# A change to a kernel

A Trainium2 kernel in Tile. Each change is traced through the code before it is run; then its result is given, and at the end why.

## The inputs

From the reference program:

~~~python
D_MODEL = 1024
BATCH = 1
SEQ = 512
DEPTH = 1
CHUNK = 64
LEFT_CHUNKS = 8
BAND = (LEFT_CHUNKS + 1) * CHUNK
N_HEADS = 8
HEAD_DIM = 64
D_ATTN = N_HEADS * HEAD_DIM
REL_CLIP = 128
D_CONV = 512
CONV_WIDTH = 31
N_BRANCH = 2
D_IN = 3 * D_ATTN + 2 * D_CONV + N_BRANCH * D_MODEL
D_FF = 2816
EPS = 1e-6
kernel_name = "hybrid_chunked_attn_conformer_conv_macaron"
_drawn_inputs = setup_inputs
def setup_inputs(seed: int = 0) -> dict:
    key = jax.random.key(seed)
    ks = jax.random.split(key, 32)
    L, D = DEPTH, D_MODEL
    def w(k, shape, fan_in):
        return jax.random.normal(k, shape, jnp.float32) * (fan_in ** -0.5)
    def gain(k, shape):
        return 1.0 + 0.05 * jax.random.normal(k, shape, jnp.float32)
    def small(k, shape, s=0.02):
        return s * jax.random.normal(k, shape, jnp.float32)
    return {
        "x": jax.random.normal(ks[0], (BATCH, SEQ, D), jnp.float32),
        "ffn1_norm_pre": gain(ks[1], (L, D)),
        "ffn1_w_gate": w(ks[2], (L, D, D_FF), D),
        "ffn1_w_up": w(ks[3], (L, D, D_FF), D),
        "ffn1_w_down": w(ks[4], (L, D_FF, D), D_FF),
        "ffn1_norm_post": gain(ks[5], (L, D)),
        "mix_norm_pre": gain(ks[6], (L, D)),
        "w_in": w(ks[7], (L, D, D_IN), D),
        "gate_bias": small(ks[8], (L, N_BRANCH * D), 0.1),
        "rel_table": small(ks[9], (L, N_HEADS, 2 * REL_CLIP + 1), 0.5),
        "w_attn_out": w(ks[10], (L, D_ATTN, D), D_ATTN),
        "conv_glu_bias": small(ks[11], (L, 2 * D_CONV)),
        "conv_dw_w": w(ks[12], (L, CONV_WIDTH, 1, D_CONV), CONV_WIDTH),
        "conv_dw_b": small(ks[13], (L, D_CONV)),
        "conv_ln_g": gain(ks[14], (L, D_CONV)),
        "conv_ln_b": small(ks[15], (L, D_CONV)),
        "conv_w_out": w(ks[16], (L, D_CONV, D), D_CONV),
        "w_out": w(ks[17], (L, D, D), D),
        "mix_norm_post": gain(ks[18], (L, D)),
        "ffn2_norm_pre": gain(ks[19], (L, D)),
        "ffn2_w_gate": w(ks[20], (L, D, D_FF), D),
        "ffn2_w_up": w(ks[21], (L, D, D_FF), D),
        "ffn2_w_down": w(ks[22], (L, D_FF, D), D_FF),
        "ffn2_norm_post": gain(ks[23], (L, D)),
    }
def setup_inputs(seed=0):
    import zlib
    import numpy as np
    out = dict(_drawn_inputs(seed))
    spreads = {}
    factors = {'conv_glu_bias': 3.653, 'conv_ln_b': 4.016, 'ffn2_norm_post': 3.676}
    for name, (base, spread) in spreads.items():
        noise = np.random.default_rng([zlib.crc32(name.encode()), seed]).standard_normal(out[name].shape)
        drawn = base * np.exp(spread * noise) if base else spread * noise
        out[name] = __import__('jax').numpy.asarray(drawn.astype(out[name].dtype))
    for name, factor in factors.items():
        out[name] = (out[name] * factor).astype(out[name].dtype)
    return out
~~~

## The kernel

This version passes the check below.

~~~python
from contextlib import ExitStack
import concourse.bass as bass
import concourse.tile as tile
from concourse import mybir
from concourse.masks import make_identity
from concourse._compat import with_exitstack
F32 = mybir.dt.float32
F32R = mybir.dt.float32r
AF = mybir.ActivationFunctionType
ALU = mybir.AluOpType
P = 128
S = 512
D = 1024
NT = S // P
KD = D // P
FF = 2816
NF = FF // P
H = 8
DH = 64
DC = 512
NC = DC // P
CW = 31
CLIP = 128
TAB = 2 * CLIP + 1
TABP = 640
EPS = 1e-6
C_GATE = 0
C_GLU = C_GATE + 16
C_DWW = C_GLU + 8
C_DWB = C_DWW + NC * CW
C_LNG = C_DWB + NC
C_LNB = C_LNG + NC
C_ALL = C_LNB + NC
TAIL = 4
HEAD = 4
AHEAD = 3
HALF = S // 2
@with_exitstack
def kernel_body(
    ctx: ExitStack,
    tc: tile.TileContext,
    x: bass.AP,
    gains: bass.AP,
    chan: bass.AP,
    rel: bass.AP,
    w1: bass.AP,
    wm: bass.AP,
    w2: bass.AP,
    out: bass.AP,
):
    nc = tc.nc
    ALLP = slice(None)
    const = ctx.enter_context(tc.tile_pool(name="const", bufs=1))
    gpool = ctx.enter_context(tc.tile_pool(name="gpool", bufs=2))
    raws = ctx.enter_context(tc.tile_pool(name="raws", bufs=3))
    ring = ctx.enter_context(tc.tile_pool(name="ring", bufs=6))
    upool = ctx.enter_context(tc.tile_pool(name="upool", bufs=1))
    tmps = ctx.enter_context(tc.tile_pool(name="tmps", bufs=3))
    stat = ctx.enter_context(tc.tile_pool(name="stat", bufs=8))
    psum = ctx.enter_context(tc.tile_pool(name="psum", bufs=4, space=bass.MemoryType.PSUM))
    dram = ctx.enter_context(tc.tile_pool(name="dram", bufs=1, space=bass.MemoryType.DRAM))
    def banks():
        return psum.tile([P, 2, 512], F32, name="ps")
    def wide():
        return tmps.tile([P, D], F32, name="xn")
    def split(hi, lo, src):
        nc.scalar.copy(out=hi, in_=src)
        nc.vector.tensor_tensor(out=lo, in0=src, in1=hi.bitcast(F32), op=ALU.subtract)
    blocks = [w[i] for w in (w1, wm, w2) for i in range(w.shape[0])]
    ready = []
    def weight():
        while blocks and len(ready) <= AHEAD:
            raw = raws.tile([P, 1024], F32, name="raw")
            nc.sync.dma_start(out=raw, in_=blocks.pop(0))
            pair = (ring.tile([P, 1024], F32R, name="whi"), ring.tile([P, 1024], F32R, name="wlo"))
            split(pair[0], pair[1], raw)
            ready.append(pair)
        return ready.pop(0)
    def part(pair, *idx):
        return pair[0][idx], pair[1][idx]
    def mm3(ps, a, b, start, stop):
        nc.tensor.matmul(ps, a[0], b[0], start=start, stop=False)
        nc.tensor.matmul(ps, a[0], b[1], start=False, stop=False)
        nc.tensor.matmul(ps, a[1], b[0], start=False, stop=stop)
    def gain(i):
        g = gpool.tile([P, D], F32, name="gain")
        nc.scalar.dma_start(out=g, in_=gains[i, :].partition_broadcast(P))
        return g
    def rstd_of(src, scale, junk):
        ss = stat.tile([P, 1], F32, name="ss")
        nc.scalar.activation(out=junk, in_=src, func=AF.Square, accum_out=ss)
        ms = stat.tile([P, 1], F32, name="ms")
        nc.gpsimd.tensor_scalar(ms, ss, scale / D, scale * EPS, op0=ALU.mult, op1=ALU.add)
        r = stat.tile([P, 1], F32, name="rstd")
        nc.gpsimd.tensor_tensor(r, ms, mhalf, op=ALU.pow)
        return r
    def norm(t, g):
        xn = wide()
        r = rstd_of(h[:, t, :], 1.0, xn)
        nc.vector.scalar_tensor_tensor(xn, h[:, t, :], r, g, op0=ALU.mult, op1=ALU.mult)
        return xn
    def turn(t, xn, u):
        ps = banks()
        for k in range(KD):
            nc.tensor.transpose(ps[:, k // 4, (k % 4) * P:(k % 4 + 1) * P], xn[:, k * P:(k + 1) * P], ident)
        ts = slice(t * P, (t + 1) * P)
        split(u[0][:, :, ts], u[1][:, :, ts], ps.rearrange("p b (k c) -> p (b k) c", c=P))
    def add_normed(t, y, g, scale):
        tmp = wide()
        r = rstd_of(y, scale, tmp)
        nc.vector.scalar_tensor_tensor(tmp, y, r, g, op0=ALU.mult, op1=ALU.mult)
        nc.vector.tensor_tensor(out=h[:, t, :], in0=h[:, t, :], in1=tmp, op=ALU.add)
    def new_u():
        return (upool.tile([P, KD, S], F32R, name="uh"), upool.tile([P, KD, S], F32R, name="ul"))
    def columns(w, u, ps, lo=0, hi=S, ks=range(KD)):
        for k in ks:
            mm3(ps[:, lo:hi], part(w, ALLP, slice(k * P, (k + 1) * P)),
                part(u, ALLP, k, slice(lo, hi)), k == 0, k == KD - 1)
    def rows(w, act, k, acc, t, start, stop):
        a = part(act, ALLP, k, slice(t * P, (t + 1) * P))
        for i, (ai, bi) in enumerate(((0, 0), (0, 1), (1, 0))):
            for n in range(2):
                nc.tensor.matmul(acc[:, n, :], a[ai], w[bi][:, n * 512:(n + 1) * 512],
                                 start=start and i == 0, stop=stop and i == 2)
    def row_product(n, act, done, turned):
        accs = [banks() for _ in range(NT)]
        for k in range(n - TAIL):
            w = weight()
            for t in range(NT):
                rows(w, act, k, accs[t], t, k == 0, False)
        ws = [weight() for _ in range(TAIL)]
        for t in range(NT):
            for i, w in enumerate(ws):
                k = n - TAIL + i
                rows(w, act, k, accs[t], t, k == 0, k == n - 1)
            done(t, accs[t].rearrange("p b c -> p (b c)"))
            if t >= 2:
                turned(t - 2)
    h = const.tile([P, NT, D], F32, name="h")
    g_pre = gain(0)
    for t in range(NT):
        nc.sync.dma_start(out=h[:, t, :], in_=x[t * P:(t + 1) * P, :])
    ident = const.tile([P, P], F32, name="ident")
    make_identity(nc, ident)
    mhalf = const.tile([P, 1], F32, name="mhalf")
    nc.vector.memset(mhalf, -0.5)
    def ffn(u, rest, done, turned):
        with tc.tile_pool(name="ffn_h", bufs=1) as hp:
            ht = (hp.tile([P, NF, S], F32R, name="hth"), hp.tile([P, NF, S], F32R, name="htl"))
            def hidden(j, ps):
                sh = wide()
                nc.scalar.activation(out=sh[:, 0:S], in_=ps[:, 0, :], func=AF.Silu)
                nc.vector.tensor_tensor(out=sh[:, S:], in0=sh[:, 0:S], in1=ps[:, 1, :], op=ALU.mult)
                split(ht[0][:, j, :], ht[1][:, j, :], sh[:, S:])
            ws = [weight() for _ in range(HEAD)]
            pss = [banks() for _ in range(HEAD // 2)]
            for lo in (0, HALF):
                for i, w in enumerate(ws):
                    columns(w, u, pss[i // 2][:, i % 2, :], lo, lo + HALF)
                if lo == 0:
                    rest()
            for j, ps in enumerate(pss):
                hidden(j, ps)
            for j in range(HEAD // 2, NF):
                ps = banks()
                for i in range(2):
                    columns(weight(), u, ps[:, i, :])
                hidden(j, ps)
            row_product(NF, ht, done, turned)
    xns = {}
    u1 = new_u()
    for t in range(NT):
        xns[t] = norm(t, g_pre)
        if t < 2:
            turn(t, xns[t], u1)
    g_post = gain(1)
    g_mix = gain(2)
    um = []
    ch = const.tile([P, C_ALL], F32, name="ch")
    nc.scalar.dma_start(out=ch, in_=chan)
    tab = wide()
    nc.scalar.dma_start(out=tab[0:H, 0:TAB], in_=rel)
    nc.vector.tensor_scalar(tab[0:H, 0:TAB], tab[0:H, 0:TAB], -1.0, None, op0=ALU.mult)
    nc.vector.tensor_copy(out=tab[0:H, TAB:TABP], in_=tab[0:H, TAB - 1:TAB].broadcast_to([H, TABP - TAB]))
    tab_d = dram.tile([H, TABP], F32, name="tab_d")
    nc.scalar.dma_start(out=tab_d, in_=tab[0:H, 0:TABP])
    def rest1():
        for t in (2, 3):
            turn(t, xns[t], u1)
    def done1(t, y):
        add_normed(t, y, g_post, 4.0)
        xns[t] = norm(t, g_mix)
    def turned1(t):
        if not um:
            um.append(new_u())
        turn(t, xns[t], um[0])
    ffn(u1, rest1, done1, turned1)
    um = um[0]
    with tc.tile_pool(name="mix", bufs=1) as mix:
        att = (mix.tile([P, NC, S], F32R, name="atth"), mix.tile([P, NC, S], F32R, name="attl"))
        acc = mix.tile([P, NC, S], F32, name="acc")
        cs = {}
        sgs = {}
        taps = []
        def conv(j):
            def tap(w):
                wc = ch[:, C_DWW + j * CW + w:C_DWW + j * CW + w + 1]
                if w == 0:
                    nc.vector.tensor_scalar(acc[:, j, :], cs[j][:, 0:S], wc, ch[:, C_DWB + j:C_DWB + j + 1],
                                            op0=ALU.mult, op1=ALU.add)
                else:
                    nc.vector.scalar_tensor_tensor(acc[:, j, :], cs[j][:, w:w + S], wc, acc[:, j, :],
                                                   op0=ALU.mult, op1=ALU.add)
            taps.extend((tap, w) for w in range(CW))
        def conv_steps(n):
            for _ in range(min(n, len(taps))):
                f, w = taps.pop(0)
                f(w)
        def gates(j, ps):
            sg = sgs[j] = wide() if j not in (2, 3) else gpool.tile([P, D], F32, name="gain")
            for i in range(2):
                c0 = C_GATE + 8 * i + j
                nc.scalar.activation(out=sg[:, i * S:(i + 1) * S], in_=ps[:, i, :], func=AF.Sigmoid,
                                     bias=ch[:, c0:c0 + 1])
        with tc.tile_pool(name="attn", bufs=1) as ap, tc.tile_pool(name="attn2", bufs=2) as ap2:
            vs = (ap.tile([P, NT, 512], F32R, name="vh"), ap.tile([P, NT, 512], F32R, name="vl"))
            def glu(j, ps):
                c = cs[j] = mix.tile([P, CW - 1 + S], F32, name="c", bufs=NC)
                nc.vector.memset(c[:, 0:CW - 1], 0.0)
                sb = ap2.tile([P, S], F32, name="s", bufs=4)
                c0 = C_GLU + j
                nc.scalar.activation(out=sb, in_=ps[:, 1, :], func=AF.Sigmoid, bias=ch[:, c0 + NC:c0 + NC + 1])
                nc.vector.scalar_tensor_tensor(c[:, CW - 1:], ps[:, 0, :], ch[:, c0:c0 + 1], sb,
                                               op0=ALU.add, op1=ALU.mult)
                conv(j)
            wv = [weight() for _ in range(4)]
            wab = [weight() for _ in range(2)]
            def values(b):
                ps = banks()
                for i in range(2):
                    t = 2 * b + i
                    for k in range(KD):
                        mm3(ps[:, i, :], part(um, ALLP, k, slice(t * P, (t + 1) * P)),
                            part(wv[k // 2], ALLP, slice((k % 2) * 512, (k % 2 + 1) * 512)), k == 0, k == KD - 1)
                split(vs[0][:, 2 * b:2 * b + 2, :], vs[1][:, 2 * b:2 * b + 2, :], ps)
            values(0)
            ps = banks()
            for i in range(2):
                columns(wab[i], um, ps[:, i, :], 0, HALF)
            for t in (2, 3):
                turn(t, xns[t], um)
            values(1)
            for i in range(2):
                columns(wab[i], um, ps[:, i, :], HALF, S)
            glu(0, ps)
            for j in range(1, NC):
                ps = banks()
                for i in range(2):
                    columns(weight(), um, ps[:, i, :])
                glu(j, ps)
                conv_steps(13)
            def queries_keys(ps):
                q = (ap.tile([P, S], F32R, name="qh"), ap.tile([P, S], F32R, name="ql"))
                nc.scalar.mul(out=q[0], in_=ps[:, 0, :], mul=-(DH ** -0.5))
                nc.vector.scalar_tensor_tensor(q[1], ps[:, 0, :], -(DH ** -0.5), q[0].bitcast(F32),
                                               op0=ALU.mult, op1=ALU.subtract)
                kk = (ap.tile([P, S], F32R, name="kh"), ap.tile([P, S], F32R, name="kl"))
                split(kk[0], kk[1], ps[:, 1, :])
                return q, kk
            def positions(hd):
                bias = ap2.tile([P, S], F32, name="bias")
                nc.scalar.dma_start(out=bias, in_=bass.AP(
                    tensor=tab_d.tensor, offset=tab_d.offset + hd * TABP + 1, ap=[[1, P], [1, S]]))
                nc.vector.memset(bias[0:64, 0:64], 1e30)
                return bias
            def softmax(sc, n, bias):
                s = ap2.tile([P, S], F32, name="s", bufs=4)
                mx = stat.tile([P, 1], F32, name="mx")
                nc.vector.tensor_tensor_reduce(s[:, 0:n], sc, bias[:, 0:n][:, ::-1], 1.0, 3e38,
                                               op0=ALU.add, op1=ALU.min, accum_out=mx)
                sm = stat.tile([P, 1], F32, name="sm")
                nc.scalar.activation(out=s[:, 0:n], in_=s[:, 0:n], func=AF.Exp, bias=mx, scale=-1.0, accum_out=sm)
                ri = stat.tile([P, 1], F32, name="ri")
                nc.vector.reciprocal(ri, sm)
                nc.vector.tensor_scalar(s[:, 0:n], s[:, 0:n], ri, None, op0=ALU.mult)
                return s
            def pieces(pick):
                ps = banks()
                for i in range(2):
                    w = weight()
                    for ks in (range(0, KD // 2), range(KD // 2, KD)):
                        columns(w, um, ps[:, i, :], ks=ks)
                        if i == 1 and ks.start:
                            pick(ps)
                        yield
            got = {}
            for _ in pieces(lambda ps: got.update(qk=queries_keys(ps))):
                pass
            bias = positions(0)
            def attend(hd, pv, fill):
                e = hd % 2
                rs = slice(e * DH, (e + 1) * DH)
                q, kk = got["qk"]
                ss = []
                for b in range(2):
                    sc = banks()
                    for tq in (2 * b, 2 * b + 1):
                        n = (tq + 1) * P
                        mm3(sc[:, tq % 2, 0:n], part(q, rs, slice(tq * P, n)), part(kk, rs, slice(0, n)), True, True)
                        ss.append(softmax(sc[:, tq % 2, 0:n], n, bias_of[hd]))
                if hd + 1 < H:
                    bias_of[hd + 1] = positions(hd + 1)
                pv()
                next(fill, None)
                next(fill, None)
                pt = (ap.tile([P, 3, S], F32R, name="pth"), ap.tile([P, 3, S], F32R, name="ptl"))
                for b in range(2):
                    tp = banks()
                    for tq in (2 * b, 2 * b + 1):
                        for tk in range(tq + 1):
                            nc.tensor.transpose(tp[:, tq % 2, tk * P:(tk + 1) * P], ss[tq][:, tk * P:(tk + 1) * P], ident)
                        n = min(tq + 1, 3)
                        qs = slice(tq * P, (tq + 1) * P)
                        split(pt[0][:, 0:n, qs], pt[1][:, 0:n, qs],
                              tp[:, tq % 2, 0:n * P].rearrange("p (k c) -> p k c", c=P))
                    if b == 1:
                        split(pt[0][:, 1, 0:P], pt[1][:, 1, 0:P], tp[:, 1, 3 * P:])
                    next(fill, None)
                def products():
                    po = banks()
                    for tk in range(NT):
                        r, c0, c1 = (tk, tk * P, S) if tk < 3 else (1, 0, P)
                        mm3(po[:, 0, tk * P:], part(vs, ALLP, tk, slice((hd // 2) * P, (hd // 2 + 1) * P)),
                            part(pt, ALLP, r, slice(c0, c1)), tk == 0, tk == NT - 1)
                    split(att[0][rs, hd // 2, :], att[1][rs, hd // 2, :], po[rs, 0, :])
                return products
            bias_of = {0: bias}
            pv = lambda: None
            for hd in range(H):
                if hd % 2 == 0:
                    fill = pieces(lambda ps, j=hd // 2: gates(j, ps))
                elif hd + 1 < H:
                    fill = pieces(lambda ps: got.update(qk=queries_keys(ps)))
                else:
                    fill = pieces(lambda ps: gates(4, ps))
                pv = attend(hd, pv, fill)
                conv_steps(11)
            pv()
            conv_steps(len(taps))
        with tc.tile_pool(name="mixb", bufs=1) as mb, tc.tile_pool(name="mixt", bufs=2) as mt:
            cn = []
            for t in range(NT):
                if t % 2 == 0:
                    tp = banks()
                for j in range(NC):
                    nc.tensor.transpose(tp[:, t % 2, j * P:(j + 1) * P], acc[:, j, t * P:(t + 1) * P], ident)
                st = stat.tile([P, 6], F32, name="bst")
                nc.vector.bn_stats(st, tp[:, t % 2, :])
                mv = stat.tile([P, 2], F32, name="bmv")
                nc.vector.bn_aggr(mv, st)
                va = stat.tile([P, 1], F32, name="ms")
                nc.gpsimd.tensor_scalar(va, mv[:, 1:2], EPS, None, op0=ALU.add)
                r = stat.tile([P, 1], F32, name="rstd")
                nc.gpsimd.tensor_tensor(r, va, mhalf, op=ALU.pow)
                xc = mix.tile([P, CW - 1 + S], F32, name="c", bufs=NC)
                nc.vector.tensor_scalar(xc[:, 0:S], tp[:, t % 2, :], mv[:, 0:1], r, op0=ALU.subtract, op1=ALU.mult)
                cn.append(xc)
            cv = (mb.tile([P, NC, S], F32R, name="cvh"), mb.tile([P, NC, S], F32R, name="cvl"))
            for j in range(NC):
                if j % 2 == 0:
                    tp = banks()
                for t in range(NT):
                    nc.tensor.transpose(tp[:, j % 2, t * P:(t + 1) * P], cn[t][:, j * P:(j + 1) * P], ident)
                sw = mt.tile([P, S], F32, name="sw")
                nc.scalar.activation(out=sw, in_=tp[:, j % 2, :], func=AF.Silu, scale=ch[:, C_LNG + j:C_LNG + j + 1],
                                     bias=ch[:, C_LNB + j:C_LNB + j + 1])
                split(cv[0][:, j, :], cv[1][:, j, :], sw)
            m = (mb.tile([P, KD, S], F32R, name="mh"), mb.tile([P, KD, S], F32R, name="ml"))
            def merge(j):
                w = weight()
                ps = banks()
                for i, src in enumerate((att, cv)):
                    for k in range(4):
                        c0 = (4 * i + k) * P
                        mm3(ps[:, i, :], part(w, ALLP, slice(c0, c0 + P)), part(src, ALLP, k), k == 0, k == 3)
                sg = sgs[j]
                nc.vector.tensor_tensor(out=sg, in0=sg, in1=ps.rearrange("p b c -> p (b c)"), op=ALU.mult)
                nc.vector.tensor_tensor(out=sg[:, 0:S], in0=sg[:, 0:S], in1=sg[:, S:], op=ALU.add)
                split(m[0][:, j, :], m[1][:, j, :], sg[:, 0:S])
            for j in range(5):
                merge(j)
            for j in range(5, KD):
                ps = banks()
                for i in range(2):
                    columns(weight(), um, ps[:, i, :])
                gates(j, ps)
                merge(j)
            g_post = gain(3)
            g_pre = gain(4)
            u2 = []
            def done_mix(t, y):
                add_normed(t, y, g_post, 1.0)
                xns[t] = norm(t, g_pre)
            def turned_mix(t):
                if not u2:
                    u2.append(new_u())
                turn(t, xns[t], u2[0])
            row_product(KD, m, done_mix, turned_mix)
    g_last = gain(5)
    def rest2():
        for t in (2, 3):
            turn(t, xns[t], u2[0])
    def done2(t, y):
        add_normed(t, y, g_last, 4.0)
        nc.sync.dma_start(out=out[t * P:(t + 1) * P, :], in_=h[:, t, :])
    ffn(u2[0], rest2, done2, lambda t: None)
def _column_blocks(w):
    import numpy as np
    k, n = w.shape
    return np.ascontiguousarray(w.reshape(k // P, P, n // P, P).transpose(2, 1, 0, 3)).reshape(n // P, P, k)
def _ffn_blocks(gate, up, down):
    import numpy as np
    gu = np.stack([_column_blocks(gate), _column_blocks(up)], axis=1)
    return np.concatenate([gu.reshape(-1, P, D), down.reshape(NF, P, D)])
def _mixer_blocks(w_in, w_attn_out, conv_w_out, w_out):
    import numpy as np
    q, k, v = w_in[:, 0:512], w_in[:, 512:1024], w_in[:, 1024:1536]
    a, b, g = w_in[:, 1536:2048], w_in[:, 2048:2560], w_in[:, 2560:]
    vb = v.reshape(4, 2, P, 512).transpose(0, 2, 1, 3).reshape(4, P, 1024)
    cb = np.stack([_column_blocks(a), _column_blocks(b)], axis=1).reshape(-1, P, D)
    qk = np.stack([_column_blocks(q), _column_blocks(k)], axis=1)
    gb = _column_blocks(g)
    gates = np.stack([gb[0:KD], gb[KD:]], axis=1)
    yb = np.concatenate([_column_blocks(w_attn_out), _column_blocks(conv_w_out)], axis=2)
    order = [vb, cb, qk[0]]
    for hp in range(H // 2):
        order += [gates[hp], qk[hp + 1] if hp + 1 < H // 2 else gates[4]]
    order += [yb[0:5]]
    for j in range(5, KD):
        order += [gates[j], yb[j:j + 1]]
    return np.concatenate(order + [w_out.reshape(KD, P, D)])
def kernel(**inputs):
    import numpy as np
    import concourse.bacc as _bacc
    import concourse.tile as _tile
    from concourse import mybir as _mybir
    from concourse.bass_utils import run_bass_kernel_spmd as _run
    a = {n: np.asarray(v) for n, v in inputs.items()}
    one = {n: v[0] for n, v in a.items()}
    def cols(v):
        return v.reshape(-1, P).T
    dw = one["conv_dw_w"].reshape(CW, NC, P).transpose(2, 1, 0).reshape(P, NC * CW)
    chan = np.concatenate([cols(one["gate_bias"]), cols(one["conv_glu_bias"]), dw, cols(one["conv_dw_b"]),
                           cols(one["conv_ln_g"]), cols(one["conv_ln_b"])], axis=1)
    gains = np.stack([one[n] for n in ("ffn1_norm_pre", "ffn1_norm_post", "mix_norm_pre", "mix_norm_post",
                                       "ffn2_norm_pre", "ffn2_norm_post")])
    ins = {
        "x": one["x"],
        "gains": gains,
        "chan": chan,
        "rel": one["rel_table"],
        "w1": _ffn_blocks(one["ffn1_w_gate"], one["ffn1_w_up"], one["ffn1_w_down"]),
        "wm": _mixer_blocks(one["w_in"], one["w_attn_out"], one["conv_w_out"], one["w_out"]),
        "w2": _ffn_blocks(one["ffn2_w_gate"], one["ffn2_w_up"], one["ffn2_w_down"]),
    }
    nc = _bacc.Bacc("TRN2", target_bir_lowering=False, num_devices=1, dynamic_dma_scratch_size=1024)
    arrays, args = {}, []
    for name, v in ins.items():
        v = np.ascontiguousarray(v)
        arrays[f"in_{name}"] = v
        args.append(nc.dram_tensor(f"in_{name}", v.shape, _mybir.dt.from_np(v.dtype), kind="ExternalInput").ap())
    args.append(nc.dram_tensor("out_0", (S, D), F32, kind="ExternalOutput").ap())
    with _tile.TileContext(nc) as tc:
        kernel_body(tc, *args)
    r = _run(nc, [arrays], core_ids=[0])
    return r.results[0]["out_0"].reshape(1, S, D)
~~~

## The check

Each version is built for the chip and then run in the instruction-level simulator with its race detector on. The run must end, and the outputs must be finite and agree with the reference within bounds. A version can fail by a data race, a semaphore race, a deadlock, NaN or inf, wrong values, a read of memory that it has not written, or a refusal by the build. The simulator fills memory that was never written with NaN and refuses most reads of bytes that still belong to an earlier tile. Tile gives a tile its slot at its first write; tiles of one tag take their slots in the order in which the code first writes them, while other ready work may be reordered; a deadlock over slots is found when the kernel is built. The race detector takes semaphore waits and drains, with what follows from them, as order. Queue order serves between TensorE's matmuls and transposes, except in the row-tile case below; on another engine it does not order a compute instruction's write after an earlier compute instruction's read, whatever the distance. It also counts as data races, when nothing orders them, two engines on one PSUM bank and 32-partition quadrant, reads included; two matmuls from different row tiles of one tiling mode into one bank and quadrant; and two Pool instructions in which different Q7 cores both read or both write the same 16 partitions, the cores being counted from each operand's start partition. A wait on an engine's compute instruction covers its earlier compute instructions. Most reads of SBUF or PSUM bytes last written under another tensor's name are refused, padding included.

## Change 1, to the kernel above

~~~diff
--- before.py
+++ after.py
@@ -49,6 +49,7 @@
     out: bass.AP,
 ):
     nc = tc.nc
+    ctx.enter_context(tc.manual_schedule(engines={mybir.EngineType.PE, mybir.EngineType.DVE}))
     ALLP = slice(None)
     const = ctx.enter_context(tc.tile_pool(name="const", bufs=1))
     gpool = ctx.enter_context(tc.tile_pool(name="gpool", bufs=2))
~~~

### Trace

1. The diff has one hunk. At the top of `kernel_body` it adds `ctx.enter_context(tc.manual_schedule(engines={mybir.EngineType.PE, mybir.EngineType.DVE}))`. No buffer, tag, shape, index or arithmetic changes. It touches the issue order of two queues, TensorE and VectorE, from the first pool to the end of the kernel. ScalarE, Pool and the DMA queues stay outside the set.

2. Legality. `mybir` is imported by `from concourse import mybir`, so the name resolves. The body of `manual_schedule` is not printed. Its name and engine set say that the listed engines keep the order in which the code writes their instructions. The question becomes whether the written order of PE and DVE is executable, given that a tile takes its slot at its first write and must wait for the release of an earlier tile of its tag.

3. Ring counts. `ring` has `bufs=6`, with tags `whi` and `wlo`. `weight()` loops `while blocks and len(ready) <= AHEAD` with AHEAD = 3. Call 1 creates blocks 0, 1, 2, 3 and pops 0. Call 2 creates block 4, call 3 block 5, call 4 block 6. Block 6 is the seventh tile of each tag, so it takes the slot of block 0. In steady use, the call that returns block i creates block i+3 and needs the slot of block i-3. Its matmuls are already written by then when one weight is used at a time, so that pattern closes.

4. First trip with several weights held: `ws = [weight() for _ in range(HEAD)]`, HEAD = 4, in `ffn`. All four calls come before any matmul. The DVE therefore has, in written order, the `lo` subtracts of blocks 0 to 6: `nc.vector.tensor_tensor(out=lo, in0=src, in1=hi.bitcast(F32), ...)`. The subtract of block 6 is the first write of `wlo` 6, so it waits for the last reader of `wlo` 0.

5. Last reader of `wlo` 0. The loop `for lo in (0, HALF)` uses `ws[0]` twice. The second use, `columns(w, u, ..., 256, 512)`, reads `wlo` 0 in the third matmul of `mm3` for k = 0 to 7. It also reads u columns 256 to 511, both `uh` and `ul`.

6. Who writes those columns? `if lo == 0: rest()` calls `rest1`, which does `turn(2, ...)` and `turn(3, ...)`. The `split` in each `turn` writes `ul` on VectorE, and this subtract is written after all seven weight subtracts. Could it go first? In a free schedule it can, since it is ready once the transposes and ScalarE's copy of the same `split` are done. With DVE in written order it stands behind the subtract of block 6.

7. The cycle: DVE subtract of block 6 waits for PE `columns(ws[0], 256..512)`. Those matmuls wait for the DVE subtract in `turn(2)`. That subtract follows block 6's subtract on DVE. ScalarE's freedom does not help, because `whi` 6 likewise needs the release of `whi` 0, and block 6's subtract also reads that `hi`. Blocks 0 to 3 are all present for the first half, so PE reaches the second half and stops there.

8. Does the same pattern recur? In `row_product`, TAIL = 4 and the last held call returns n-1 and creates n+2, which needs the slot of n-4. Block n-4 is read last in `rows` for t = 3. Before that on PE comes `turned(0)`, written at t = 2, whose transposes read `xns[0]` from `done(0)`. The DVE parts of `done(0)` are written after block n+2's subtract. This is a second cycle in FFN1 and again in the mixer, where later blocks exist.

9. Other tags before the first stop. PSUM `ps` has four two-bank slots: two for `turn(0)` and `turn(1)`, two for `pss`, and `turn(2)` reuses the first after its split was written. Tag `xn` has three slots: `xns[3]` follows the reads of `xns[0]` by `turn(0)`, and `tab` follows those of `xns[1]`. Both close in written order.

10. Values, written bits and operand rules are unchanged, and added ordering on two queues introduces no unordered access. The forecast rests on written order being kept. The cycle in step 7 is met first, involves no timing, and holds on every schedule that respects the two orders. A deadlock over the `wlo` slots is forecast, to be found as the schedule is built.

Verdict before the run: it deadlocks (chance of passing: 9 in 100).

### Result

The version deadlocked.

~~~text
DeadlockException: Deadlock detected!
Tile whi_208 (needed by I-210, InstTensorCopy from kernel.py::68) is waiting for a slot of tag 'whi' (without tag= or offset=, a tile's tag is its name) of pool 'ring' (bufs=6); all of that tag's slots are held by whi_172, whi_178, whi_184, whi_190, whi_196, whi_202.
Tile raw_505 (needed by I-506, InstDMACopy from kernel.py::75) is waiting for a slot of tag 'raw' (without tag= or offset=, a tile's tag is its name) of pool 'raws' (bufs=3); all of that tag's slots are held by raw_206, raw_439, raw_469.
If the tiles on a line above must be live at the same time, raise bufs= for their tag or give some of them another tag.
  line 474, in kernel: with _tile.TileContext(nc) as tc:
~~~

## Trying a fix

Steps 4 to 7 found it: `whi_208` is block 6, and `whi_172` to `whi_202` are blocks 0 to 5. Step 8 adds TAIL; `wv` plus `wab` hold six weights across turns likewise. Held plus ready blocks must stay within six; more buffers would cost scarce SBUF.

~~~diff
--- before.py
+++ after.py
@@ -70,6 +70,6 @@
     blocks = [w[i] for w in (w1, wm, w2) for i in range(w.shape[0])]
     ready = []
-    def weight():
-        while blocks and len(ready) <= AHEAD:
+    def weight(held=0):
+        while blocks and len(ready) <= min(AHEAD, 5 - held):
             raw = raws.tile([P, 1024], F32, name="raw")
             nc.sync.dma_start(out=raw, in_=blocks.pop(0))
@@ -130,5 +130,5 @@
             for t in range(NT):
                 rows(w, act, k, accs[t], t, k == 0, False)
-        ws = [weight() for _ in range(TAIL)]
+        ws = [weight(i) for i in range(TAIL)]
         for t in range(NT):
             for i, w in enumerate(ws):
@@ -154,5 +154,5 @@
                 nc.vector.tensor_tensor(out=sh[:, S:], in0=sh[:, 0:S], in1=ps[:, 1, :], op=ALU.mult)
                 split(ht[0][:, j, :], ht[1][:, j, :], sh[:, S:])
-            ws = [weight() for _ in range(HEAD)]
+            ws = [weight(i) for i in range(HEAD)]
             pss = [banks() for _ in range(HEAD // 2)]
             for lo in (0, HALF):
@@ -235,6 +235,6 @@
                                                op0=ALU.add, op1=ALU.mult)
                 conv(j)
-            wv = [weight() for _ in range(4)]
-            wab = [weight() for _ in range(2)]
+            wv = [weight(i) for i in range(4)]
+            wab = [weight(4 + i) for i in range(2)]
             def values(b):
                 ps = banks()
~~~

After a held call, held blocks plus ready ones number at most six: 4 + 2 for HEAD and TAIL, 6 + 0 for `wv` and `wab`. Each new block then takes a slot whose readers are already written. Block order, SBUF size and arithmetic stay as they were. The remaining risk is another cycle in the written order, in PSUM or the attention tags, that the first deadlock hid; counts of `ps`, `xn`, `s` and `gain` close. Chance of passing: 87 in 100.

The patched version passed the check.

The run confirms that the four hunks together let the build finish and the outputs agree; the patched version was not run on a chip. It does not show that each is needed, since no hunk ran alone. The patch cures the fault for the check and keeps both queues in written order. It gives up prefetch depth: two blocks stay ready after HEAD and TAIL, none after `wab`.

## Why change 1 failed

The rule comes from the check's text: a tile takes its slot at its first write and waits until one is released. Under a fixed queue order, an instruction written behind a waiting one on the same queue cannot run to free that slot. Before the change, DVE was free to run `turn(2)`'s subtract ahead of block 6's, which protected these lines. The body of `manual_schedule` is not printed; the runs fit its keeping written order.

On a chip. The build stops while the instructions are being ordered, so no program exists and nothing reaches a chip.

The trace in hindsight. Steps 4 to 7 decided it. Step 10 is false in "A deadlock over the `wlo` slots": the message names `whi`, needed by the ScalarE copy I-210, and `raw`; step 7 had noted that `whi` 6 waits likewise. Steps 2 and 10 guessed at the unprinted body of `manual_schedule`, and the results fit the guess. Step 8's second cycle in `row_product` was never met by a run, since the build stopped earlier and the patched version limits the prefetch there too. The trace passes over a similar hold of six blocks, `wv` and `wab`, before `turn(2)` and `turn(3)` in the mixer; the patched version covers it as well.

To carry over. When a change fixes the written order of some engines, check each place where held and prefetched tiles outnumber a tag's slots: the work that frees the oldest slot must not depend on an instruction that stands, on a fixed queue, behind one that waits for that slot, directly or through another engine.
